# Re-timing of the latent-branch stages, lambda stages and output-gate splits, with a separate square buffer for the second latent norm

A Trainium2 kernel in raw Bass, reviewed for correctness before it was run.

## The reference

~~~python
import math
import jax, jax.numpy as jnp
from jax import lax
import numpy as np
D_MODEL = 2048
BATCH = 1
SEQ = 256
DEPTH = 2
N_META = 16
GRID_W = 64
Q_BLOCK = 128
MIX_WIDTH = D_MODEL
BRANCH_W = MIX_WIDTH // 4
EPS = 1e-6
ROPE_THETA = 500000.0
AXIAL_THETA = 10000.0
A_V_DIM = 128
A_HEADS = BRANCH_W // A_V_DIM
A_QK_DIM = A_V_DIM // 2
A_ROT = A_QK_DIM // 4
B_HEAD_DIM = 128
B_HEADS = BRANCH_W // B_HEAD_DIM
B_KV_HEADS = B_HEADS // 2
C_V_DIM = 128
C_HEADS = BRANCH_W // C_V_DIM
C_NOPE = 128
C_ROPE = 64
C_Q_LORA = 3 * D_MODEL // 16
C_KV_LORA = D_MODEL // 8
POOL_WINDOWS = (2, 4, 8, 16)
D_GROUPS = len(POOL_WINDOWS)
D_GROUP_DIM = BRANCH_W // D_GROUPS
IN_SIZES = (
    A_HEADS * 2 * A_QK_DIM,
    A_HEADS * 2 * A_QK_DIM,
    A_HEADS * A_V_DIM,
    BRANCH_W,
    B_HEADS * B_HEAD_DIM,
    B_KV_HEADS * B_HEAD_DIM,
    B_KV_HEADS * B_HEAD_DIM,
    BRANCH_W,
    C_Q_LORA,
    C_KV_LORA,
    C_ROPE,
    BRANCH_W,
    BRANCH_W,
    BRANCH_W,
)
IN_COLS = sum(IN_SIZES)
kernel_name = 'hybrid_parallel_heads_encoder'
def rms_norm(x, w):
    x32 = x.astype(jnp.float32)
    y = x32 * lax.rsqrt(jnp.mean(x32 * x32, axis=-1, keepdims=True) + EPS)
    return (y * w.astype(jnp.float32)).astype(x.dtype)
def rope_table(pos, dim, theta):
    inv = theta ** (-jnp.arange(0, dim, 2, dtype=jnp.float32) / dim)
    ang = pos.astype(jnp.float32)[:, None] * inv[None, :]
    return jnp.cos(ang), jnp.sin(ang)
def apply_rope(x, cos, sin):
    half = x.shape[-1] // 2
    x1, x2 = x[..., :half], x[..., half:]
    c = cos.astype(x.dtype)
    s = sin.astype(x.dtype)
    return jnp.concatenate([x1 * c - x2 * s, x1 * s + x2 * c], axis=-1)
def softmax32(s, scale):
    return jax.nn.softmax(s.astype(jnp.float32) * scale, axis=-1)
def over_query_blocks(attend, qs):
    meta = tuple(q[:, :N_META] for q in qs)
    def to_blocks(q):
        b, l = q.shape[:2]
        n = (l - N_META) // Q_BLOCK
        return jnp.moveaxis(q[:, N_META:].reshape(b, n, Q_BLOCK, *q.shape[2:]), 1, 0)
    blocks = tuple(to_blocks(q) for q in qs)
    out = lax.map(lambda qb: attend(*qb), blocks)
    out = jnp.moveaxis(out, 0, 1)
    out = out.reshape(out.shape[0], -1, *out.shape[3:])
    return jnp.concatenate([attend(*meta), out], axis=1)
def diff_attention(q_raw, k_raw, v_raw, q_norm_w, k_norm_w, lam_params, subln_w, lambda_init, cos, sin):
    b, l = q_raw.shape[:2]
    q = rms_norm(q_raw.reshape(b, l, A_HEADS, 2, A_QK_DIM), q_norm_w)
    k = rms_norm(k_raw.reshape(b, l, A_HEADS, 2, A_QK_DIM), k_norm_w)
    c, s = cos[:, None, None, :], sin[:, None, None, :]
    q = jnp.concatenate([apply_rope(q[..., :A_ROT], c, s), q[..., A_ROT:]], axis=-1)
    k = jnp.concatenate([apply_rope(k[..., :A_ROT], c, s), k[..., A_ROT:]], axis=-1)
    v = v_raw.reshape(b, l, A_HEADS, A_V_DIM)
    lp = lam_params.astype(jnp.float32)
    lam = jnp.exp(jnp.sum(lp[0] * lp[1])) - jnp.exp(jnp.sum(lp[2] * lp[3])) + lambda_init
    scale = A_QK_DIM ** -0.5
    def attend(qb):
        p = softmax32(jnp.einsum('bqhmd,bkhmd->bhmqk', qb, k), scale)
        w = (p[:, :, 0] - lam * p[:, :, 1]).astype(v.dtype)
        return jnp.einsum('bhqk,bkhd->bqhd', w, v)
    o = over_query_blocks(attend, (q,))
    o = rms_norm(o, subln_w) * (1.0 - lambda_init)
    return o.reshape(b, l, BRANCH_W)
def axial_gqa(q_raw, k_raw, v_raw, q_norm_w, k_norm_w, cos_r, sin_r, cos_c, sin_c):
    b, l = q_raw.shape[:2]
    q = rms_norm(q_raw.reshape(b, l, B_HEADS, B_HEAD_DIM), q_norm_w)
    k = rms_norm(k_raw.reshape(b, l, B_KV_HEADS, B_HEAD_DIM), k_norm_w)
    v = v_raw.reshape(b, l, B_KV_HEADS, B_HEAD_DIM)
    half = B_HEAD_DIM // 2
    def axial(t):
        return jnp.concatenate([
            apply_rope(t[..., :half], cos_r[:, None, :], sin_r[:, None, :]),
            apply_rope(t[..., half:], cos_c[:, None, :], sin_c[:, None, :])], axis=-1)
    q, k = axial(q), axial(k)
    rep = B_HEADS // B_KV_HEADS
    scale = B_HEAD_DIM ** -0.5
    def attend(qb):
        bq, nq = qb.shape[:2]
        qg = qb.reshape(bq, nq, B_KV_HEADS, rep, B_HEAD_DIM)
        p = softmax32(jnp.einsum('bqgrd,bkgd->bgrqk', qg, k), scale).astype(v.dtype)
        return jnp.einsum('bgrqk,bkgd->bqgrd', p, v).reshape(bq, nq, BRANCH_W)
    return over_query_blocks(attend, (q,))
def latent_attention(cq_raw, ckv_raw, kr_raw, q_lat_w, kv_lat_w, w_uq, w_ukv, q_norm_w, k_norm_w, cos, sin):
    b, l = cq_raw.shape[:2]
    c_q = rms_norm(cq_raw, q_lat_w)
    c_kv = rms_norm(ckv_raw, kv_lat_w)
    q = jnp.einsum('blr,rn->bln', c_q, w_uq).reshape(b, l, C_HEADS, C_NOPE + C_ROPE)
    kv = jnp.einsum('blr,rn->bln', c_kv, w_ukv).reshape(b, l, C_HEADS, C_NOPE + C_V_DIM)
    q_nope = rms_norm(q[..., :C_NOPE], q_norm_w[:C_NOPE])
    q_rope = apply_rope(rms_norm(q[..., C_NOPE:], q_norm_w[C_NOPE:]), cos[:, None, :], sin[:, None, :])
    k_nope = rms_norm(kv[..., :C_NOPE], k_norm_w[:C_NOPE])
    v = kv[..., C_NOPE:]
    k_rope = apply_rope(rms_norm(kr_raw, k_norm_w[C_NOPE:]), cos, sin)
    scale = (C_NOPE + C_ROPE) ** -0.5
    def attend(qn, qr):
        s = (jnp.einsum('bqhd,bkhd->bhqk', qn, k_nope).astype(jnp.float32)
             + jnp.einsum('bqhd,bkd->bhqk', qr, k_rope).astype(jnp.float32))
        p = softmax32(s, scale).astype(v.dtype)
        return jnp.einsum('bhqk,bkhd->bqhd', p, v).reshape(qn.shape[0], qn.shape[1], BRANCH_W)
    return over_query_blocks(attend, (q_nope, q_rope))
def multiscale_pool(u, w_group, scale):
    b, l, _ = u.shape
    u32 = u.astype(jnp.float32)
    cs = jnp.concatenate([jnp.zeros((b, 1, BRANCH_W), jnp.float32), lax.cumsum(u32, axis=1)], axis=1)
    t = jnp.arange(l)
    outs = []
    for g, w in enumerate(POOL_WINDOWS):
        lo = jnp.clip(t - w // 2, 0, l)
        hi = jnp.clip(t + w - w // 2, 0, l)
        sl = slice(g * D_GROUP_DIM, (g + 1) * D_GROUP_DIM)
        csg = cs[..., sl]
        cnt = (hi - lo).astype(jnp.float32)[None, :, None]
        mean = (jnp.take(csg, hi, axis=1) - jnp.take(csg, lo, axis=1)) / cnt
        outs.append(mean - u32[..., sl])
    pooled = jnp.stack(outs, axis=2).astype(u.dtype)
    mixed = jnp.einsum('blgc,gcd->blgd', pooled, w_group).reshape(b, l, BRANCH_W)
    return mixed * scale
def hybrid_layer(x, norm_w, w_in, w_out, a_q_norm, a_k_norm, a_lambda, a_subln, b_q_norm, b_k_norm,
                 c_q_lat_norm, c_kv_lat_norm, c_w_uq, c_w_ukv, c_q_norm, c_k_norm, d_w_group, d_scale,
                 lambda_init, tabs):
    cos_a, sin_a, cos_r, sin_r, cos_c, sin_c, cos_m, sin_m = tabs
    h = rms_norm(x, norm_w)
    proj = jnp.einsum('bld,dn->bln', h, w_in)
    split_points = [int(v) for v in np.cumsum(IN_SIZES)[:-1]]
    (aq, ak, av, ag, bq, bk, bv, bg, cq, ckv, ckr, cg, du, dg) = jnp.split(proj, split_points, axis=-1)
    ya = diff_attention(aq, ak, av, a_q_norm, a_k_norm, a_lambda, a_subln, lambda_init, cos_a, sin_a)
    yb = axial_gqa(bq, bk, bv, b_q_norm, b_k_norm, cos_r, sin_r, cos_c, sin_c)
    yc = latent_attention(cq, ckv, ckr, c_q_lat_norm, c_kv_lat_norm, c_w_uq, c_w_ukv, c_q_norm, c_k_norm, cos_m, sin_m)
    yd = multiscale_pool(du, d_w_group, d_scale)
    y = jnp.concatenate([ya * jax.nn.silu(ag), yb * jax.nn.silu(bg),
                         yc * jax.nn.silu(cg), yd * jax.nn.silu(dg)], axis=-1)
    return x + jnp.einsum('bln,nd->bld', y, w_out)
def setup_inputs(seed: int = 0) -> dict:
    key = jax.random.key(seed)
    ks = jax.random.split(key, 24)
    f32 = jnp.float32
    def nrm(k, shape, scale):
        return jax.random.normal(k, shape, f32) * scale
    def gain(k, shape):
        return 1.0 + 0.02 * jax.random.normal(k, shape, f32)
    return {
        'x': nrm(ks[0], (BATCH, SEQ, D_MODEL), 1.0),
        'meta_tokens': nrm(ks[1], (N_META, D_MODEL), 1.0),
        'norm_w': gain(ks[2], (DEPTH, D_MODEL)),
        'w_in': nrm(ks[3], (DEPTH, D_MODEL, IN_COLS), D_MODEL ** -0.5),
        'w_out': nrm(ks[4], (DEPTH, MIX_WIDTH, D_MODEL), MIX_WIDTH ** -0.5),
        'a_q_norm': gain(ks[5], (DEPTH, A_QK_DIM)),
        'a_k_norm': gain(ks[6], (DEPTH, A_QK_DIM)),
        'a_lambda': nrm(ks[7], (DEPTH, 4, A_QK_DIM), 0.1),
        'a_subln': gain(ks[8], (DEPTH, A_V_DIM)),
        'b_q_norm': gain(ks[9], (DEPTH, B_HEAD_DIM)),
        'b_k_norm': gain(ks[10], (DEPTH, B_HEAD_DIM)),
        'c_q_lat_norm': gain(ks[11], (DEPTH, C_Q_LORA)),
        'c_kv_lat_norm': gain(ks[12], (DEPTH, C_KV_LORA)),
        'c_w_uq': nrm(ks[13], (DEPTH, C_Q_LORA, C_HEADS * (C_NOPE + C_ROPE)), C_Q_LORA ** -0.5),
        'c_w_ukv': nrm(ks[14], (DEPTH, C_KV_LORA, C_HEADS * (C_NOPE + C_V_DIM)), C_KV_LORA ** -0.5),
        'c_q_norm': gain(ks[15], (DEPTH, C_NOPE + C_ROPE)),
        'c_k_norm': gain(ks[16], (DEPTH, C_NOPE + C_ROPE)),
        'd_w_group': nrm(ks[17], (DEPTH, D_GROUPS, D_GROUP_DIM, D_GROUP_DIM), D_GROUP_DIM ** -0.5),
        'd_scale': gain(ks[18], (DEPTH, BRANCH_W)),
    }
def reference(x, meta_tokens, norm_w, w_in, w_out, a_q_norm, a_k_norm, a_lambda, a_subln, b_q_norm, b_k_norm,
              c_q_lat_norm, c_kv_lat_norm, c_w_uq, c_w_ukv, c_q_norm, c_k_norm, d_w_group, d_scale):
    b, n_tok, d = x.shape
    rows = n_tok // GRID_W
    l = N_META + n_tok
    h = jnp.concatenate([jnp.broadcast_to(meta_tokens[None].astype(x.dtype), (b, N_META, d)), x], axis=1)
    pos = jnp.arange(l, dtype=jnp.int32)
    cos_a, sin_a = rope_table(pos, A_ROT, ROPE_THETA)
    cos_m, sin_m = rope_table(pos, C_ROPE, ROPE_THETA)
    row_pos = jnp.concatenate([jnp.full((N_META,), -1, jnp.int32),
                               jnp.repeat(jnp.arange(rows, dtype=jnp.int32), GRID_W)])
    col_pos = jnp.concatenate([jnp.arange(N_META, dtype=jnp.int32),
                               jnp.tile(jnp.arange(GRID_W, dtype=jnp.int32), rows)])
    cos_r, sin_r = rope_table(row_pos, B_HEAD_DIM // 2, AXIAL_THETA)
    cos_c, sin_c = rope_table(col_pos, B_HEAD_DIM // 2, AXIAL_THETA)
    tabs = (cos_a, sin_a, cos_r, sin_r, cos_c, sin_c, cos_m, sin_m)
    for i in range(DEPTH):
        lambda_init = 0.8 - 0.6 * math.exp(-0.3 * i)
        h = hybrid_layer(h, norm_w[i], w_in[i], w_out[i], a_q_norm[i], a_k_norm[i], a_lambda[i], a_subln[i],
                         b_q_norm[i], b_k_norm[i], c_q_lat_norm[i], c_kv_lat_norm[i], c_w_uq[i], c_w_ukv[i],
                         c_q_norm[i], c_k_norm[i], d_w_group[i], d_scale[i], lambda_init, tabs)
    return h[:, N_META:]
_drawn_inputs = setup_inputs
def setup_inputs(seed=0):
    import zlib
    import numpy as np
    out = dict(_drawn_inputs(seed))
    spreads = {}
    factors = {'norm_w': 3.504,
     'a_q_norm': 8.0,
     'a_k_norm': 8.0,
     'a_subln': 30.103,
     'b_q_norm': 8.0,
     'b_k_norm': 8.0,
     'c_q_lat_norm': 8.0,
     'c_kv_lat_norm': 8.0,
     'c_q_norm': 8.0,
     'c_k_norm': 8.0,
     'd_scale': 8.0}
    for name, (base, spread) in spreads.items():
        noise = np.random.default_rng([zlib.crc32(name.encode()), seed]).standard_normal(out[name].shape)
        drawn = base * np.exp(spread * noise) if base else spread * noise
        out[name] = __import__('jax').numpy.asarray(drawn.astype(out[name].dtype))
    for name, factor in factors.items():
        out[name] = (out[name] * factor).astype(out[name].dtype)
    return out
~~~

## The kernel before

This version passed the check below.

Parts that the change does not touch are left out, as marked.

~~~python
import math
from contextlib import ExitStack
import numpy as np
from concourse import mybir
D_MODEL, SEQ, DEPTH, N_META, GRID_W = 2048, 256, 2, 16, 64
L = N_META + SEQ
EPS = 1e-6
KT = D_MODEL // 128
CK = 4
CHUNK = CK * 256
N_PAIRS = 23
O_PAIRS = D_MODEL // 256
U_CHUNKS = 5
LEAD_PAIRS = 4
SLOTS = 4 * N_PAIRS + U_CHUNKS + 4 * O_PAIRS
ENTRIES = (SLOTS + 1) // 2
RAW, RING, AHEAD = 3, 4, 3
WARM = 5
K_BLOCKS = [(0, 128), (128, 128), (256, L - 256)]
OFF = dict(aq=0, ak=512, av=1024, ag=1536, bq=2048, bk=2560, bv=2816, bg=3072, cq=3584, ckv=3968,
           ckr=4224, cg=4288, du=4800, dg=5312)
PAIRS = [("cq", 0), ("ckv", 0), ("cqr", 2), ("cg", 0), ("cg", 2), ("du", 0), ("du", 2),
         ("aq", 0), ("ak", 0), ("av", 0), ("ag", 0), ("aq", 2), ("ak", 2), ("av", 2), ("ag", 2),
         ("bk", 0), ("bv", 0), ("bq", 0), ("bg", 0), ("bq", 2), ("bg", 2), ("dg", 0), ("dg", 2)]
PC = dict(norm=0, aq=16, ak=17, sub=18, bq=19, bk=21, cq=23, ckv=26, qn=28, qr=30, kn=31, kr=33, dsc=34)
N_PAR = 38
B_HEAD_AT = (0, 2, 1, 3)
PAIRED = ("bq", "bk", "qn", "kn")
N_MATS = 4 * 128
CC = dict(ident=0, ones=128, halves=256, swap32=384, edge=N_MATS,
          **{name: N_MATS + 64 + L * i
             for i, name in enumerate(("cos_a", "sin_a", "neg_b", "cos_b", "sin_b", "cos_c", "sin_c"))})
N_CONST = N_MATS + 64 + 7 * L
def lambda_init(layer):
    return 0.8 - 0.6 * math.exp(-0.3 * layer)
def pair_slot(p):
    return 4 * p + (U_CHUNKS if p >= LEAD_PAIRS else 0)
def pair_end(layer, p):
    return 6 + p if layer == 0 and p < 2 else pair_slot(p) + 3
def out_end(n):
    return pair_slot(N_PAIRS) + (6 + n if n < 2 else 4 * n + 3)
def first_query(layer):
    return N_META if layer == DEPTH - 1 else 0
def query_tiles(layer):
    q0 = first_query(layer)
    return [(q, min(128, L - q)) for q in range(q0, L, 128)]
def summed_with(layer, i):
    tiles = query_tiles(layer)
    if tiles[-1][1] < 128 and i >= len(tiles) - 2:
        return len(tiles) - 2, len(tiles) - 1
    return i, i
OUT_ORDER = (0, 2, 1, 3)
FIRST_STEP = {("c", 0): (5, 3), ("c", 2): (7, 1), ("a", 0): (10, 2), ("a", 1): (12, 1), ("a", 2): (14, 1),
              ("a", 3): (16, 1), ("b", 0): (19, -1), ("b", 2): (21, 0)}
GATE_LATER = {("cg", 0): 5, ("cg", 1): 4, ("cg", 2): 0, ("cg", 3): 2, ("ag", 0): 0, ("ag", 1): 2, ("ag", 2): 2,
              ("ag", 3): 1, ("bg", 0): 0, ("bg", 1): 2, ("bg", 2): 0, ("bg", 3): 1, ("dg", 0): 0, ("dg", 1): 2,
              ("dg", 2): 0, ("dg", 3): 1}
def score_steps(layer):
    n = len(query_tiles(layer))
    first = {key: pair_slot(p) + more for key, (p, more) in FIRST_STEP.items()}
    return [(s0 + 2 * i, b, h, i) for (b, h), s0 in first.items() for i in range(n)]
AT_TENSOR = dict(chunk=0.5, score=0.515, lat_stat=0.595, xsum=0.6, rope_stat=0.6, sub_stat=0.6, mix=0.605, pv=0.61,
                 p_turn=0.863, v_turn=1.817)
AT_SCALAR = dict(rope_fin=-0.166, lat_fin=0.07, mix_out=0.09, lat_pre=0.097, sub_fin=0.1, rope_pre=0.11,
                 y_split=0.205, xscale=0.283, sub_pre=0.439, x_out=0.55, p_out=0.56, gate=0.574, s_exp=0.579,
                 lift=0.6, up_out=0.705, split=0.71, x_square=0.72, y_gate=0.23, lam_exp=0.793, v_out=1.297)
AT_VECTOR = dict(sq_sum=0.2, rope_mid=0.25, s_max=-0.418, lam_dot=-0.35, sub_fin=-0.345, rope_fin=-0.34, lat_fin=0.055, head_out=0.17,
                 y_split=0.19, pool=0.266, xscale=0.283, gate=0.336, s_scale=0.491, x_out=0.512, rescale=0.55,
                 x_add=0.614, split=0.71, lam_out=0.82, y_gate=0.284)
MOVED = {("split", 1, 56): 0.54, ("lift", 1, 2, 1): 0.49, ("lift", 0, 22, 0): -0.39, ("split", 1, 102): 0.87,
         ("rescale", 0, 20, 1): 1.01, ("split", 1, 101): 0.95}
def make_plan(at_engine):
    plan = []
    def at(slot, stage):
        kind = "y_gate" if stage[:2] == ("y_split", "gate") else stage[0]
        if kind in at_engine:
            plan.append((slot + at_engine[kind] + MOVED.get(stage, 0), len(plan), stage))
    for n in (0, 1):
        plan += [(-11, 2 * n, ("split_half", n)), (-11, 2 * n + 1, ("x_half", n))]
    for s in range(1, AHEAD + 1):
        plan.append((-10 + 2 * s, 0, ("split", 0, s)))
    plan += [(-5, 0, ("x_first", 0, 1)), (-3, 0, ("x_first", 0, 2)), (2.9, 0, ("x_first", 0, 3))]
    for g in range(DEPTH * SLOTS):
        at(g, ("chunk", *divmod(g, SLOTS)))
        if AHEAD < g + AHEAD < DEPTH * SLOTS:
            at(g, ("split", *divmod(g + AHEAD, SLOTS)))
    for l in range(DEPTH):
        g0 = l * SLOTS
        if l == 0:
            for c in range(4):
                at(c + 5, ("x_square", l, c))
            for n in range(3):
                at(n + 7, ("x_add", l, n))
            for n, stage in enumerate(("lam_dot", "lam_exp", "lam_out")):
                at(13 + n, (stage, l))
        at(g0 + (2 if l else 10), ("xsum", l))
        at(g0 + (3 if l else 11), ("xscale", l))
        for p, (kind, i0) in enumerate(PAIRS):
            end = g0 + pair_end(l, p)
            for j in (0, 1):
                at(end, ("lift", l, p, j))
                at(end if l else max(11, end), ("rescale", l, p, j))
                s = end + 1 + j
                if kind in ("aq", "ak"):
                    at(s, ("rope_pre", l, kind, i0 + j, j))
                    at(s, ("rope_stat", l, kind, i0 + j))
                    at(s + 1, ("rope_fin", l, kind, i0 + j))
                elif kind in ("bq", "bk"):
                    if j == 0:
                        at(s, ("rope_pre", l, kind, i0 // 2, None))
                        at(s, ("sq_sum", "rope", l, kind, i0 // 2))
                        at(s, ("rope_mid", l, kind, i0 // 2))
                        at(s + 1, ("rope_stat", l, kind, i0 // 2))
                        at(s + 2, ("rope_fin", l, kind, i0 // 2))
                elif kind in ("av", "bv"):
                    at(s, ("v_turn", l, kind, i0 + j, j))
                    at(s + 1, ("v_out", l, kind, i0 + j))
                elif kind in ("ag", "bg", "cg", "dg"):
                    s = end + 1 + GATE_LATER[(kind, i0 + j)]
                    at(s, ("gate", l, kind, i0 + j, j))
                    if kind == "dg":
                        at(s + 1, ("y_split", "gate", l, kind, i0 + j, j))
                elif kind == "du":
                    at(s, ("pool", l, i0 + j, j))
                    at(s + 1, ("mix", l, i0 + j))
                    at(s + 2, ("mix_out", l, i0 + j))
        s = g0 + pair_slot(3)
        for n, key in enumerate(("cq", "ckv")):
            at(s + n, ("lat_pre", l, key))
            at(s + n, ("sq_sum", "lat", l, key))
            at(s + n + 1, ("lat_stat", l, key))
            at(s + n + 2, ("lat_fin", l, key))
            at(s + 2 + 2 * n, ("y_split", "lat_fin", l, key))
        at(s + 4, ("rope_pre", l, "kr", 0, None))
        at(s + 5, ("rope_stat", l, "kr", 0))
        at(s + 6, ("rope_fin", l, "kr", 0))
        for c in range(U_CHUNKS):
            at(s + 4 + c, ("up_out", l, c))
        posts = [("qn", 0), ("kn", 0), ("qr", 0), ("qn", 1), ("kn", 1), ("qr", 1)]
        for n, (key, i) in enumerate(posts):
            s = g0 + pair_slot(4) + 1 + n
            at(s, ("rope_pre", l, key, i, None))
            if key in PAIRED:
                at(s, ("sq_sum", "rope", l, key, i))
            at(s + 1, ("rope_stat", l, key, i))
            at(s + 2, ("rope_fin", l, key, i))
        last = len(query_tiles(l)) - 1
        for n, (s, b, h, i) in enumerate(score_steps(l)):
            s += g0
            at(s, ("score", l, n))
            at(s + 1, ("s_max", l, n))
            at(s + 1, ("s_exp", l, n))
            at(s + 1, ("s_scale", l, n))
            at(s + 2, ("p_turn", l, n))
            at(s + 3, ("p_out", l, n))
            if i < summed_with(l, i)[1]:
                continue
            at(s + 3, ("pv", l, n))
            if b != "a":
                at(s + 4, ("head_out", l, n))
                at(s + 4, ("y_split", "head_out", l, n))
            elif i == last:
                s = sub_slot(l, n, s + 4)
                at(s, ("sub_pre", l, n))
                at(s, ("sub_stat", l, n))
                at(s + 1, ("sub_fin", l, n))
                at(s + 1, ("y_split", "sub_fin", l, n))
        for n in range(O_PAIRS):
            at(g0 + out_end(n), ("x_out", l, n))
    return [("setup", 0)] + [stage for _, _, stage in sorted(plan)]
def sub_slot(l, n, s):
    taken = set()
    for p, (kind, _) in enumerate(PAIRS):
        if kind in ("aq", "ak", "bq", "bk"):
            taken |= {pair_slot(p) + 4, pair_slot(p) + 5}
    while s - l * SLOTS in taken:
        s += 1
    return s
def build(nc, xt, w_stream, params, lam_rows, consts, out):
    F32, F32R = mybir.dt.float32, mybir.dt.float32r
    ALU, ACT, AX = mybir.AluOpType, mybir.ActivationFunctionType, mybir.AxisListType
    ctx = ExitStack()
    def sb(name, shape, dt=F32):
        return ctx.enter_context(nc.sbuf_tensor(name, shape, dt))
    def bank(name):
        return ctx.enter_context(nc.psum_tensor(name, [128, 512], F32))
    def sem(name):
        return ctx.enter_context(nc.semaphore(name))
# ... lines 189 to 201 left out
    g_st = sb("g_st", [128, 4, L])
    c_st = sb("c_st", [128, 8, L])
    row = sb("row", [128, 2, L + 16])
    sq = sb("sq", [128, 4, L])
    qw = sb("qw", [128, 2, L])
    rn = sb("rn", [128, L])
    tab = sb("tab", [128, 2, L + 16])
    ta, tb = tab[:, 0, :], tab[:, 1, :]
    gate_e = c_st[:, 4, :]
    pooled = sb("pooled", [128, L])
    probs = sb("probs", [128, 2, 2, L])
# ... lines 213 to 217 left out
    stat = sb("stat", [128, 8])
    lam_in = v_st[:, 0, 0:DEPTH * 256]
    lam_sum = sb("lam_sum", [128, DEPTH * 2])
    neg_lam = sb("neg_lam", [128, DEPTH])
    sub_w = sb("sub_w", [128, DEPTH])
    eps_c = sb("eps_c", [128, 1])
    dense = [bank("dense0"), bank("dense1")]
    norm_ps, swap_ps = bank("norm_ps"), bank("swap_ps")
    s_ps = [bank("s_ps0"), bank("s_ps1")]
    t_ps, o_ps = bank("t_ps"), bank("o_ps")
    def const(name, n=L):
        return con[:, CC[name]:CC[name] + n]
    ident, ones, halves = const("ident", 128), const("ones", 128), const("halves", 128)
    swap = {"c": const("swap32", 128)}
    def pcol(l, name, i=0):
        c = l * N_PAR + PC[name] + i
        return par[:, c:c + 1]
    LATENT = {"cq": (0, 3), "ckv": (3, 2)}
    SCALE = {"a": 64 ** -0.5, "b": 128 ** -0.5, "c": 192 ** -0.5}
# ... lines 237 to 280 left out
    UP_TILES = 13
# ... lines 282 to 440 left out
    def y_tile(*source):
# ... lines 442 to 447 left out
        if source[0] == "gate":
            r = rows_of("d", source[3])
            return n, lambda y: y[:, r, t0:L], c_st[:, source[3], t0:L], (gate_done, gate_no[source])
        _, b, h, i = score_steps(l)[source[2]]
        r = rows_of(b, h)
# ... lines 453 to 470 left out
    for stg in vector_plan:
        if stg[0] != "y_split":
            continue
        stg = stg[1:]
# ... lines 475 to 499 left out
    def bank_of(tile):
        if tile in side:
            l, j = side[tile]
            return (t_ps, o_ps)[j] if l is None else (norm_ps, swap_ps)[j]
        return dense[tile % 2]
    def wait_tile(eng, l, kind, a, j):
# ... lines 506 to 510 left out
    def _(sp):
        for n in (0, 1):
            at = slice(CHUNK // 2 * n, CHUNK // 2 * n + CHUNK // 2)
            sp.dma_start(raw[:, 0, at], w_stream[0, :, at]).then_inc(s_first[0] if n else s_half, 16)
            sp.dma_start(x[:, 2 * n:2 * n + 2, :], xt[:, 2 * n:2 * n + 2, :]).then_inc(s_x[0] if n else s_x_half, 16)
        for c in range(1, 4):
            at = slice(CHUNK * (c % 2), CHUNK * (c % 2) + CHUNK)
            sp.dma_start(raw[:, c // 2, at], w_stream[c // 2, :, at]).then_inc(s_first[c], 16)
            if c != 2:
                q = (c + 1) // 2
                sp.dma_start(x[:, 4 * q:4 * q + 4, :], xt[:, 4 * q:4 * q + 4, :]).then_inc(s_x[q], 16)
        for e in range(2, DEPTH * ENTRIES):
            if e >= RAW:
                l, n = divmod(e - RAW, ENTRIES)
                s_last = 2 * n + 1 - (1 if 2 * n + 1 >= u_end else 0)
                if 2 * n + 1 == u_end:
                    s_last = u_end - 1
                sp.wait_ge(lo_ready, l * SLOTS + s_last + 1)
            if e % ENTRIES == 0 and e:
                l = e // ENTRIES
                sp.wait_ge(mixed_ps, 4 * l)
                sp.dma_start(d_w[:, :], consts[:, N_CONST + 512 * l:N_CONST + 512 * l + 512]).then_inc(s_dw, 16)
            sp.dma_start(raw[:, e % RAW, :], w_stream[e, :, :]).then_inc(s_raw[e % RAW], 16)
            if e == 2:
                sp.dma_start(x[:, 12:16, :], xt[:, 12:16, :]).then_inc(s_x[3], 16)
            if e == 5:
                sp.dma_start(con[:, 0:N_MATS], consts[:, 0:N_MATS]).then_inc(s_const, 16)
            if e == 6:
                sp.dma_start(con[:, N_MATS:N_CONST], consts[:, N_MATS:N_CONST]).then_inc(s_tab, 16)
                sp.dma_start(lam_in, lam_rows).then_inc(s_lam, 16)
                sp.dma_start(d_w[:, :], consts[:, N_CONST:N_CONST + 512]).then_inc(s_dw, 16)
        q0 = first_query(DEPTH - 1)
        for n in range(O_PAIRS):
            sp.wait_ge(xt_taken, 2 * O_PAIRS * (DEPTH - 1) + 2 * n + 2)
            sp.dma_start(out[:, 2 * n:2 * n + 2, :], x[:, 2 * n:2 * n + 2, q0:L]).then_inc(s_stored, 16)
        sp.wait_ge(s_stored, 16 * O_PAIRS)
    @block.tensor
    def _(pe):
        def warm_up(_):
            pe.wait_ge(warm_zero, 1)
            for _ in range(WARM):
                nc.tensor.matmul(s_ps[0][:, 0:L], g_st[:, 0, 0:128], g_st[:, 1, :], start=True, stop=True)
        def three(ps, whi, wlo, xhi, xlo, first, last):
            nc.tensor.matmul(ps, whi, xhi, start=first, stop=False)
            nc.tensor.matmul(ps, whi, xlo, start=False, stop=False)
            return nc.tensor.matmul(ps, wlo, xhi, start=False, stop=last)
        def bank_for(tile):
            if tile in side:
# ... lines 559 to 563 left out
                else:
                    last = [st for st in swap_list if st[1] == l][-1]
                    pe.wait_ge(takes_swap[last[0]], swap_taken_value(last))
            elif tile >= 2:
                before_it = tile - 2 if tile - 2 not in side else tile - 4
# ... lines 569 to 614 left out
        def up_chunk(l, c, hi, lo):
            if c == 0:
                pe.wait_ge(y_ready, y_count[(l, "cq")])
            if c == 3:
                pe.wait_ge(y_ready, y_count[(l, "ckv")])
# ... lines 620 to 650 left out
        def xsum(l):
            pe.wait_ge(acc_ready, 1 + KT * l)
            pe.wait_ge(s_const, 16)
            norm_free("xsum", l)
            nc.tensor.matmul(norm_ps[:, 0:L], ones, acc[:, :], start=True, stop=True).then_inc(stat_done, 1)
        def rope_stat(l, key, i):
            branch, _ = rope[key]
            t0 = rope_from(l, key)
            if key in PAIRED:
                pe.wait_ge(summed, sum_no[("rope", l, key, i)])
            else:
                pe.wait_ge(pre_done, pre_no[("rope_pre", l, key, i)])
            norm_free("rope_stat", l, key, i)
            sums = nc.tensor.matmul(norm_ps[:, t0:L], halves, sq[:, 2 * parity("rope_stat", l, key, i), t0:L],
                                    start=True, stop=True)
            if branch == "c":
                swap_free("rope_stat", l, key, i)
                sums = nc.tensor.matmul(swap_ps[:, t0:L], swap[branch],
                                        qw[:, parity("rope_stat", l, key, i), t0:L], start=True, stop=True)
            sums.then_inc(stat_done, 1)
        def lat_stat(l, key):
            pe.wait_ge(summed, sum_no[("lat", l, key)])
            norm_free("lat_stat", l, key)
            nc.tensor.matmul(norm_ps[:, 0:L], ones, sq[:, 0, :], start=True, stop=True).then_inc(stat_done, 1)
        def v_turn(l, kind, i, j):
            pe.wait_ge(scaled, scaled_of(l, kind, i))
            swap_free("v_turn", l, kind, i, j)
            for b, (t, n) in enumerate(K_BLOCKS):
                mm = nc.tensor.transpose(swap_ps[0:n, 128 * b:128 * b + 128], row[:, j, 8 + t:8 + t + n], ident)
            mm.then_inc(turned_v, 1)
        def mix(l, g):
            pe.wait_ge(pooled_ready, 4 * l + g + 1)
            if g == 0:
                pe.wait_ge(s_dw, 16 * (l + 1))
            swap_free("mix", l, g)
            nc.tensor.matmul(swap_ps[:, 0:L], d_w[:, 128 * g:128 * g + 128], pooled[:, :],
                             start=True, stop=True).then_inc(mixed_ps, 1)
        def score(l, n):
            _, branch, h, i = score_steps(l)[n]
            q, nq = query_tiles(l)[i]
            k = step_no[(l, n)]
            for key, hh in needs_of(branch, h):
# ... lines 693 to 697 left out
            else:
                k0 = h if branch == "c" else 0
                parts = [(q_st[:, h, :], k_st[:, k0, :]), (q_st[:, h + 1, :], k_st[:, k0 + 1, :])]
            if branch == "c":
                parts.append((c_st[:, 6 + h // 2, :], c_st[:, 5, :]))
            for n_part, (queries, keys) in enumerate(parts):
                for m in (0, 1):
                    half = slice(64 * m, 64 * m + 64)
                    mm = nc.tensor.matmul(s_ps[m][0:nq, 0:L], queries[half, q:q + nq], keys[half, :],
                                          start=n_part == 0, stop=n_part == len(parts) - 1)
            mm.then_inc(scores_ready, 1)
        def p_turn(l, n):
# ... lines 710 to 715 left out
            for m in range(1 if branch == "a" else 2):
                if m and o_before[k]:
                    pe.wait_ge(o_taken, o_before[k])
                for b, (t, nk) in enumerate(K_BLOCKS):
                    mm = nc.tensor.transpose(turned(m, b, nk, nq),
                                             probs[0:nq, k % 2, m, t:t + nk], ident[0:nq, 0:nq])
            mm.then_inc(turned_p, 1)
        def pv(l, n):
# ... lines 724 to 733 left out
            for m in range(1 if branch == "a" else 2):
                vh = m if branch == "b" else h + m
                c = q if branch == "a" else max(nq, 128) * m
                for b in range(len(K_BLOCKS)):
                    mm = nc.tensor.matmul(o_ps[:, c:c + nq], v_st[:, b, 128 * vh:128 * vh + 128],
                                          p_t[:, m, b, 0:nq], start=b == 0, stop=b == 2)
            mm.then_inc(pv_done, 1)
        def sub_stat(l, n):
            pe.wait_ge(pre_done, pre_no[("sub_pre", l, n)])
            norm_free("sub_stat", l, n)
            t0 = first_query(l)
            nc.tensor.matmul(norm_ps[:, t0:L], ones, sq[:, 2 * parity("sub_stat", l, n), t0:L],
                             start=True, stop=True).then_inc(stat_done, 1)
        run = dict(setup=warm_up, chunk=chunk, xsum=xsum, rope_stat=rope_stat, lat_stat=lat_stat, v_turn=v_turn, mix=mix,
                   score=score, p_turn=p_turn, pv=pv, sub_stat=sub_stat)
        for stage, *what in tensor_plan:
# ... lines 750 to 752 left out
    def _(act):
# ... lines 754 to 809 left out
        def lift(l, p, j):
            kind, i0 = PAIRS[p]
            ps = wait_tile(act, l, "in", p, j)
            if not uses_row(kind):
# ... lines 814 to 817 left out
            else:
                prev = previous_row(l, p)
                if prev:
# ... lines 821 to 828 left out
                    elif pk[1] == "g":
                        act.wait_ge(gate_done, gate_no[("gate", prev[0], pk, i, j)])
            signal(nc.scalar.activation(tile_place(l, p, j), ps[:, 0:L - tile_from(l, kind)], ACT.Copy), lifted,
                   scaled_no[(l, p, j)])
        def up_out(l, c):
            for j in range(up_tiles(c)):
# ... lines 835 to 839 left out
                elif c == 2:
                    out_, free = c_st[:, 6 + j, q0:L], (scores_ready, store_free(l, "c", "q", j))
                elif c == 3:
                    out_, free = k_st[:, j, :], (scores_ready, store_free(l, "c", "k", j))
# ... lines 844 to 849 left out
                signal(nc.scalar.activation(out_, src, ACT.Copy), up_taken, UP_TILES * l + up_no(c, j))
        def buffers_free(*stage):
            stats, fins = halves_free(*stage)
            if stats > 0:
                act.wait_ge(stat_done, stats)
            if fins:
                act.wait_ge(fin_done, fins)
        def rope_pre(l, key, i, j):
# ... lines 858 to 861 left out
                    act.wait_ge(scaled, scaled_of(l, key, 2 * i + t))
            elif key not in ("qn", "kn", "qr"):
                act.wait_ge(scaled, scaled_of(l, key, i))
            buffers_free("rope_stat", l, key, i)
            half = parity("rope_stat", l, key, i)
            if key in PAIRED:
                signal(nc.scalar.activation(sq[:, 2 * half:2 * half + 2, t0:L], pair_source(key, i)[:, :, t0:L],
                                            ACT.Square), pre_done, pre_no[("rope_pre", l, key, i)])
                return
            src = rope_source(key, i, j)[:, t0:L]
            square = nc.scalar.activation(sq[:, 2 * half, t0:L], src, ACT.Square)
            if branch:
                link(square)
                square = nc.scalar.activation(qw[:, half, t0:L], src, ACT.Copy, scale=pcol(l, key))
            signal(square, pre_done, pre_no[("rope_pre", l, key, i)])
        def lat_pre(l, key):
            k0, n = LATENT[key]
            act.wait_ge(scaled, scaled_no[(l, 2, 0) if key == "cq" else (l, 1, 1)])
            buffers_free("lat_stat", l, key)
            signal(nc.scalar.activation(sq[:, 0:n, :], c_st[:, k0:k0 + n, :], ACT.Square), pre_done,
                   pre_no[("lat_pre", l, key)])
        def sub_pre(l, n):
            t0 = first_query(l)
            act.wait_ge(pv_done, sums_before[step_no[(l, n)] + 1])
            buffers_free("sub_stat", l, n)
            signal(nc.scalar.activation(sq[:, 2 * parity("sub_stat", l, n), t0:L], o_ps[:, t0:L], ACT.Square), pre_done,
                   pre_no[("sub_pre", l, n)])
        def inverse_root(stat_stage, fin_stage, width, t0, out_):
            n = norm_order[stat_stage]
            act.wait_ge(stat_done, n + 1)
            if fins_before[fin_stage]:
                act.wait_ge(fin_done, fins_before[fin_stage])
            link(nc.scalar.activation(rn[:, t0:L], norm_ps[:, t0:L], ACT.Ln, scale=1.0 / width, bias=eps_c[:, 0:1]))
            signal(nc.scalar.activation(out_, rn[:, t0:L], ACT.Exp, scale=-0.5), rn_ready, n + 1)
        def xscale(l):
            if l:
                act.wait_ge(scaled, 2 * N_PAIRS * l)
            inverse_root(("xsum", l), ("xscale", l), D_MODEL, 0, rinv[:, :])
# ... lines 900 to 902 left out
        def lat_fin(l, key):
            k0, n = LATENT[key]
            inverse_root(("lat_stat", l, key), ("lat_fin", l, key), 128 * n, 0, rn[:, :])
        def sub_fin(l, n):
            t0 = first_query(l)
            inverse_root(("sub_stat", l, n), ("sub_fin", l, n), 128, t0, rn[:, t0:L])
        def y_split(*source):
            n, out_, src, ready = y_tile(*source)
            l = source[1]
# ... lines 912 to 916 left out
            signal(nc.scalar.activation(out_(y_hi), src, ACT.Copy), y_hi_done, n)
        def gate(l, kind, i, j):
            t0 = gate_from(l)
            n = gate_no[("gate", l, kind, i, j)]
            act.wait_ge(scaled, scaled_of(l, kind, i))
            act.wait_ge(y_ready, y_count[(l, "ckv")])
# ... lines 923 to 935 left out
        def mix_out(l, g):
            n = 4 * l + g + 1
            act.wait_ge(mixed_ps, n)
            act.wait_ge(y_ready, y_count[(l, "ckv")])
            signal(nc.scalar.activation(c_st[:, g, :], swap_ps[:, 0:L], ACT.Copy, scale=pcol(l, "dsc", g)), mixed, n)
        def s_exp(l, n):
            k = step_no[(l, n)]
# ... lines 943 to 977 left out
    def _(dve):
# ... lines 979 to 1007 left out
        def x_add(l, n):
            a = square_store(0)
            dve.wait_ge(sq_x, n + 2)
            link(nc.vector.tensor_tensor(a, a, square_store(n + 1), ALU.add))
            if n < 2:
                return
            link(nc.vector.tensor_tensor(a[:, 0:2, :], a[:, 0:2, :], a[:, 2:4, :], ALU.add))
            signal(nc.vector.tensor_tensor(acc[:, :], a[:, 0, :], a[:, 1, :], ALU.add), acc_ready, 1)
        def lam_dot(_):
            dve.wait_ge(s_lam, 16)
            for l in range(DEPTH):
                v = lam_in.rearrange("p (l a b d) -> p l a b d", l=DEPTH, a=2, b=2)
                for a in (0, 1):
                    link(nc.vector.tensor_tensor(ta[:, 0:64], v[:, l, a, 0, :], v[:, l, a, 1, :], ALU.mult))
                    link(nc.vector.reduce_sum(lam_sum[:, 2 * l + a:2 * l + a + 1], ta[:, 0:64], AX.X))
            signal(nc.vector.memset(stat[:, :], 0.0), lam_ready, 1)
        def lam_out(_):
            dve.wait_ge(lam_exp, 1)
            for l in range(DEPTH):
                li = lambda_init(l)
                c = slice(l, l + 1)
                link(nc.vector.tensor_tensor(neg_lam[:, c], lam_sum[:, 2 * l + 1:2 * l + 2],
                                             lam_sum[:, 2 * l:2 * l + 1], ALU.subtract))
                link(nc.vector.tensor_scalar(neg_lam[:, c], neg_lam[:, c], -li, None, ALU.add))
                link(nc.vector.tensor_scalar(sub_w[:, c], pcol(l, "sub"), 1.0 - li, None, ALU.mult))
        def x_tile(l, kt):
            n = KT * (l - 1) + kt
            dve.wait_ge(sq_x, 4 + n + 1)
            if kt == 0:
                dve.wait_ge(stat_done, norm_order[("xsum", l - 1)] + 1)
                add = nc.vector.tensor_copy(acc[:, :], sq[:, 0, :])
            else:
                add = nc.vector.tensor_tensor(acc[:, :], acc[:, :], sq[:, kt % 2, :], ALU.add)
            signal(add, acc_ready, 1 + n + 1)
            x_lo(l, kt)
        def x_lo(l, kt):
# ... lines 1044 to 1048 left out
        def x_out(l, n):
            t0 = first_query(l)
            for j in (0, 1):
                kt = 2 * n + j
                ps = wait_tile(dve, l, "out", n, j)
                signal(nc.vector.tensor_tensor(x[:, kt, t0:L], x[:, kt, t0:L], ps[:, 0:L - t0], ALU.add),
                       xt_taken, KT * l + kt + 1)
            if l < DEPTH - 1:
# ... lines 1057 to 1059 left out
            g = l * SLOTS + s
            e, half = entry(l, s)
            n = chunk_size(s)
            dve.wait_ge(hi_ready, g + 1)
            signal(nc.vector.tensor_tensor(w_lo[:, g % RING, 0:n], raw[:, e % RAW, CHUNK * half:CHUNK * half + n],
                                           w_hi[:, g % RING, 0:n].bitcast(F32), ALU.subtract), lo_ready, g + 1)
        def rescale(l, p, j):
            dve.wait_ge(lifted, scaled_no[(l, p, j)])
            out_ = tile_place(l, p, j)
            dve.wait_ge(rn_ready, norm_order[("xsum", l)] + 1)
            signal(nc.vector.tensor_tensor(out_, out_, rinv[:, tile_from(l, PAIRS[p][0]):L], ALU.mult), scaled,
                   scaled_no[(l, p, j)])
        def sq_sum(what, l, key, i=None):
            n = sum_no[(what, l, key) if i is None else (what, l, key, i)]
            if what == "lat":
                dve.wait_ge(pre_done, pre_no[("lat_pre", l, key)])
                if key == "cq":
                    link(nc.vector.tensor_tensor(sq[:, 1, :], sq[:, 1, :], sq[:, 2, :], ALU.add))
                signal(nc.vector.tensor_tensor(sq[:, 0, :], sq[:, 0, :], sq[:, 1, :], ALU.add), summed, n)
                return
            t0, half = rope_from(l, key), parity("rope_stat", l, key, i)
            dve.wait_ge(pre_done, pre_no[("rope_pre", l, key, i)])
            a, b = sq[:, 2 * half, t0:L], sq[:, 2 * half + 1, t0:L]
            signal(nc.vector.tensor_tensor(a, a, b, ALU.add), summed, n)
        def rope_mid(l, key, i):
            t0 = rope_from(l, key)
            n = L - t0
            out_, t = pair_target(key, i)[:, :, t0:L], tab[:, :, t0:L]
            tables = con[:, CC["neg_b"]:CC["neg_b"] + 3 * L].rearrange("p (a t) -> p a t", a=3)
            x1, x2 = (twice(row[:, j, 8 + t0:8 + L], n) for j in (0, 1))
            free = max(store_free(l, "b", key[-1], 2 * i + j) for j in (0, 1))
            if free:
                dve.wait_ge(scores_ready, free)
            link(nc.vector.scalar_tensor_tensor(t, x1, pcol(l, key, 0), tables[:, 1:3, t0:L], ALU.mult, ALU.mult))
            signal(nc.vector.scalar_tensor_tensor(out_, x2, pcol(l, key, 1), tables[:, 0:2, t0:L],
                                                  ALU.mult, ALU.mult), rotated, mid_no[(l, key, i)])
            link(nc.vector.tensor_tensor(out_, out_, t, ALU.add))
        def pair_fin(l, key, i):
            t0 = rope_from(l, key)
            out_ = pair_target(key, i)[:, :, t0:L]
            dve.wait_ge(rn_ready, norm_order[("rope_stat", l, key, i)] + 1)
            if key in ("bq", "bk"):
                last = nc.vector.tensor_tensor(out_, out_, twice(rn[:, t0:L], L - t0), ALU.mult)
            else:
                for j in (0, 1):
                    o = out_[:, j, :]
                    last = nc.vector.scalar_tensor_tensor(o, o, pcol(l, key, j), rn[:, t0:L], ALU.mult, ALU.mult)
                    if j == 0:
                        link(last)
            signal(last, fin_done, fin_no[("rope_fin", l, key, i)])
        def rope_fin(l, key, i):
            if key in PAIRED:
# ... lines 1112 to 1116 left out
            if branch:
# ... lines 1118 to 1120 left out
                if branch == "a":
                    dve.wait_ge(pre_done, pre_no[("rope_pre", l, key, i)])
                    partner = ta[:, t0:L]
                    link(nc.vector.stream_shuffle(partner, qw[:, half, t0:L], [d ^ 8 for d in range(32)]))
                else:
                    dve.wait_ge(stat_done, norm_order[("rope_stat", l, key, i)] + 1)
                link(nc.vector.tensor_tensor(ta[:, t0:L], partner, sin, ALU.mult))
                link(nc.vector.tensor_tensor(tb[:, t0:L], qw[:, half, t0:L], cos, ALU.mult))
                link(nc.vector.tensor_tensor(tb[:, t0:L], tb[:, t0:L], ta[:, t0:L], ALU.add))
                if branch == "a":
                    free = store_free(l, branch, key[-1], i)
                    if free:
                        dve.wait_ge(scores_ready, free)
            dve.wait_ge(rn_ready, norm_order[("rope_stat", l, key, i)] + 1)
            last = nc.vector.tensor_tensor(out_, tb[:, t0:L], rn[:, t0:L], ALU.mult)
            signal(last, fin_done, fin_no[("rope_fin", l, key, i)])
        def y_split(*source):
            n, out_, src, _ = y_tile(*source)
            dve.wait_ge(y_hi_done, n)
            signal(nc.vector.tensor_tensor(out_(y_lo), src, out_(y_hi).bitcast(F32), ALU.subtract), y_ready, n)
        def lat_fin(l, key):
            k0, n = LATENT[key]
            dve.wait_ge(rn_ready, norm_order[("lat_stat", l, key)] + 1)
            for k in range(k0, k0 + n):
                ins = nc.vector.scalar_tensor_tensor(c_st[:, k, :], c_st[:, k, :], pcol(l, key, k - k0), rn[:, :],
                                                     ALU.mult, ALU.mult)
                if k < k0 + n - 1:
                    link(ins)
            signal(ins, fin_done, fin_no[("lat_fin", l, key)])
# ... lines 1150 to 1157 left out
        def head_out(l, n):
# ... lines 1159 to 1162 left out
            signal(nc.vector.tensor_tensor(pair_view(yt, nq), pair_view(o_ps, nq), g_st[:, h:h + 2, q:q + nq],
                                           ALU.mult), o_taken, o_before[k] + 1)
        def gate(l, kind, i, j):
            t0 = gate_from(l)
            n = gate_no[("gate", l, kind, i, j)]
# ... lines 1168 to 1225 left out
        for stage, *what in vector_plan:
            if stage in ("rope_mid", "rope_fin") and not waited[0]:
                dve.wait_ge(s_tab, 16)
                waited[0] = True
            if stage in run:
                run[stage](*what)
    ctx.close()
def constants():
# ... lines 1234 to 1250 left out
    cols = np.concatenate([np.arange(N_META), np.tile(np.arange(GRID_W), SEQ // GRID_W)])
# ... lines 1252 to 1269 left out
B_HALVES = [list(range(a, a + 32)) + list(range(a + 64, a + 96)) for a in (0, 32)]
def pack_weights(w_in, w_out, uq, ukv):
    stream = np.zeros((DEPTH * ENTRIES, 128, 2, CHUNK), w_in.dtype)
    for l in range(DEPTH):
        wi = w_in[l].reshape(KT, 128, -1)
        wo = w_out[l].reshape(KT, 128, -1)[[0, 1, 2, 3] + [4 + h for h in B_HEAD_AT] + list(range(8, KT))]
        n = l * 2 * ENTRIES
        def add(block):
            nonlocal n
            b = block.transpose(1, 0, 2).reshape(128, -1)
# ... lines 1280 to 1335 left out
def kernel(**inputs):
# ... lines 1337 to 1349 left out
    args = [nc.dram_tensor(f"{n}_dram", a.shape, mybir.dt.from_np(a.dtype), kind="ExternalInput").ap()
            for n, a in arrays.items()]
    out = nc.dram_tensor("out_dram", (128, KT, SEQ), mybir.dt.float32, kind="ExternalOutput").ap()
# ... lines 1353 to 1357 left out
~~~

## The change

The change loosens the static schedule of each layer. The second head pair of the latent branch is normalised two slots later and scored two slots later, the last gate splits move back one slot, and the lambda computation moves forward with its DMA issued one entry earlier. The second latent norm now keeps its squares in `sq[:, 1:3]`. ScalarE can then start on it once VectorE has summed the first latent's squares, without waiting for TensorE to read that sum.

~~~diff
--- before.py
+++ after.py
@@ -49,9 +49,9 @@
     if tiles[-1][1] < 128 and i >= len(tiles) - 2:
         return len(tiles) - 2, len(tiles) - 1
     return i, i
 OUT_ORDER = (0, 2, 1, 3)
-FIRST_STEP = {("c", 0): (5, 3), ("c", 2): (7, 1), ("a", 0): (10, 2), ("a", 1): (12, 1), ("a", 2): (14, 1),
+FIRST_STEP = {("c", 0): (5, 3), ("c", 2): (7, 3), ("a", 0): (10, 2), ("a", 1): (12, 1), ("a", 2): (14, 1),
               ("a", 3): (16, 1), ("b", 0): (19, -1), ("b", 2): (21, 0)}
 GATE_LATER = {("cg", 0): 5, ("cg", 1): 4, ("cg", 2): 0, ("cg", 3): 2, ("ag", 0): 0, ("ag", 1): 2, ("ag", 2): 2,
               ("ag", 3): 1, ("bg", 0): 0, ("bg", 1): 2, ("bg", 2): 0, ("bg", 3): 1, ("dg", 0): 0, ("dg", 1): 2,
               ("dg", 2): 0, ("dg", 3): 1}
@@ -91,9 +91,9 @@
                 at(c + 5, ("x_square", l, c))
             for n in range(3):
                 at(n + 7, ("x_add", l, n))
             for n, stage in enumerate(("lam_dot", "lam_exp", "lam_out")):
-                at(13 + n, (stage, l))
+                at(10 + n, (stage, l))
         at(g0 + (2 if l else 10), ("xsum", l))
         at(g0 + (3 if l else 11), ("xscale", l))
         for p, (kind, i0) in enumerate(PAIRS):
             end = g0 + pair_end(l, p)
@@ -118,9 +118,9 @@
                 elif kind in ("ag", "bg", "cg", "dg"):
                     s = end + 1 + GATE_LATER[(kind, i0 + j)]
                     at(s, ("gate", l, kind, i0 + j, j))
                     if kind == "dg":
-                        at(s + 1, ("y_split", "gate", l, kind, i0 + j, j))
+                        at(s + 2, ("y_split", "gate", l, kind, i0 + j, j))
                 elif kind == "du":
                     at(s, ("pool", l, i0 + j, j))
                     at(s + 1, ("mix", l, i0 + j))
                     at(s + 2, ("mix_out", l, i0 + j))
@@ -137,9 +137,9 @@
         for c in range(U_CHUNKS):
             at(s + 4 + c, ("up_out", l, c))
         posts = [("qn", 0), ("kn", 0), ("qr", 0), ("qn", 1), ("kn", 1), ("qr", 1)]
         for n, (key, i) in enumerate(posts):
-            s = g0 + pair_slot(4) + 1 + n
+            s = g0 + pair_slot(4) + 1 + n + (2 if i else 0)
             at(s, ("rope_pre", l, key, i, None))
             if key in PAIRED:
                 at(s, ("sq_sum", "rope", l, key, i))
             at(s + 1, ("rope_stat", l, key, i))
@@ -533,12 +533,12 @@
             sp.dma_start(raw[:, e % RAW, :], w_stream[e, :, :]).then_inc(s_raw[e % RAW], 16)
             if e == 2:
                 sp.dma_start(x[:, 12:16, :], xt[:, 12:16, :]).then_inc(s_x[3], 16)
             if e == 5:
+                sp.dma_start(lam_in, lam_rows).then_inc(s_lam, 16)
                 sp.dma_start(con[:, 0:N_MATS], consts[:, 0:N_MATS]).then_inc(s_const, 16)
             if e == 6:
                 sp.dma_start(con[:, N_MATS:N_CONST], consts[:, N_MATS:N_CONST]).then_inc(s_tab, 16)
-                sp.dma_start(lam_in, lam_rows).then_inc(s_lam, 16)
                 sp.dma_start(d_w[:, :], consts[:, N_CONST:N_CONST + 512]).then_inc(s_dw, 16)
         q0 = first_query(DEPTH - 1)
         for n in range(O_PAIRS):
             sp.wait_ge(xt_taken, 2 * O_PAIRS * (DEPTH - 1) + 2 * n + 2)
@@ -670,9 +670,10 @@
             sums.then_inc(stat_done, 1)
         def lat_stat(l, key):
             pe.wait_ge(summed, sum_no[("lat", l, key)])
             norm_free("lat_stat", l, key)
-            nc.tensor.matmul(norm_ps[:, 0:L], ones, sq[:, 0, :], start=True, stop=True).then_inc(stat_done, 1)
+            nc.tensor.matmul(norm_ps[:, 0:L], ones, sq[:, 0 if key == "cq" else 1, :],
+                             start=True, stop=True).then_inc(stat_done, 1)
         def v_turn(l, kind, i, j):
             pe.wait_ge(scaled, scaled_of(l, kind, i))
             swap_free("v_turn", l, kind, i, j)
             for b, (t, n) in enumerate(K_BLOCKS):
@@ -876,10 +877,14 @@
             signal(square, pre_done, pre_no[("rope_pre", l, key, i)])
         def lat_pre(l, key):
             k0, n = LATENT[key]
             act.wait_ge(scaled, scaled_no[(l, 2, 0) if key == "cq" else (l, 1, 1)])
-            buffers_free("lat_stat", l, key)
-            signal(nc.scalar.activation(sq[:, 0:n, :], c_st[:, k0:k0 + n, :], ACT.Square), pre_done,
+            if key == "cq":
+                buffers_free("lat_stat", l, key)
+            else:
+                act.wait_ge(summed, sum_no[("lat", l, "cq")])
+            first = 0 if key == "cq" else 1
+            signal(nc.scalar.activation(sq[:, first:first + n, :], c_st[:, k0:k0 + n, :], ACT.Square), pre_done,
                    pre_no[("lat_pre", l, key)])
         def sub_pre(l, n):
             t0 = first_query(l)
             act.wait_ge(pv_done, sums_before[step_no[(l, n)] + 1])
@@ -1074,9 +1079,12 @@
             if what == "lat":
                 dve.wait_ge(pre_done, pre_no[("lat_pre", l, key)])
                 if key == "cq":
                     link(nc.vector.tensor_tensor(sq[:, 1, :], sq[:, 1, :], sq[:, 2, :], ALU.add))
-                signal(nc.vector.tensor_tensor(sq[:, 0, :], sq[:, 0, :], sq[:, 1, :], ALU.add), summed, n)
+                    last = nc.vector.tensor_tensor(sq[:, 0, :], sq[:, 0, :], sq[:, 1, :], ALU.add)
+                else:
+                    last = nc.vector.tensor_tensor(sq[:, 1, :], sq[:, 1, :], sq[:, 2, :], ALU.add)
+                signal(last, summed, n)
                 return
             t0, half = rope_from(l, key), parity("rope_stat", l, key, i)
             dve.wait_ge(pre_done, pre_no[("rope_pre", l, key, i)])
             a, b = sq[:, 2 * half, t0:L], sq[:, 2 * half + 1, t0:L]
~~~

## The check

The check is the build for the chip, then a run in the instruction-level simulator with its race detector on. The run must end, and the outputs must be finite and agree with the reference within bounds. The ways it can end:

A. it passes
B. a data race: two accesses to the same memory (SBUF, PSUM or DRAM) that nothing orders, a PSUM bank conflict among them
C. a semaphore race: a wait that different increments can meet, or an increment or clear that is not ordered with a wait and can change what the wait sees
D. deadlock or hang: instructions wait on each other for ever, whether the build finds the cycle, the simulator stops, or the run times out
E. NaN or inf turns up in an output or on the way
F. wrong values: finite, but they differ from the reference by more than the check allows
G. a read of memory that was never written or still holds another tile's data, or an access out of bounds
H. the build refuses the kernel: no space, an operand or instruction that the hardware rules do not allow, or a check of the builder such as low-precision accumulation
I. the chip stops the program with an error

## The review, before the run

Stage order on each engine comes from sorting slot plus offset, so every moved stage has to be re-sorted against its new neighbours.

**Latent squares: safe.**
- `cq` writes `sq[0:3]`. VectorE folds 2 into 1 and 1 into 0, and TensorE reads `sq[0]`.
- `ckv` now writes `sq[1:3]` after `act.wait_ge(summed, sum_no[("lat", l, "cq")])`, when both rows are dead. It sums into `sq[1]`, and TensorE reads `sq[1]`.
- The next writer of `sq` is `rope_pre` of `kr`, at ScalarE slot 16.11. ScalarE's `lat_fin` of `ckv` at 15.07 has already waited for that statistic. This holds even if `halves_free`, which is not shown, still assumes `ckv` uses only half 0.

**Lambda: safe.**
- The DMA is now issued after `lo_ready >= 6`, that is after the split at slot 2.71. `lam_dot` runs at 9.65, `lam_exp` at 11.79 and `lam_out` at 12.82.
- These keep their order. `ta` has no rope user before slot 16.

**Gate splits: safe.**
- They move to slots 95, 97, 99 and 100. The first output chunk that needs them is at 97 + 6 = 103.
- ScalarE offsets (0.205, then 0.23) and VectorE offsets (0.19, then 0.284) keep the same relative order, so the `y_hi_done` and `y_ready` numbering agrees.

**Scores of ("c", 2): safe.** They move to 36, 38 and 40. The `a` scores start at 47. The next write of `q_st[2:4]` comes from pair 11, whose end is slot 52.

**Posts for i = 1: least trusted.**
- `pair_slot(4)` is 21, so `qr` 1 (n = 5) has s = 21 + 1 + 5 + 2 = 29.
- Its `rope_stat` is on TensorE at 30.6. Its VectorE `rope_fin` is at 31 − 0.34 = 30.66. Before the change these were 28.6 and 28.66.
- This stage uses `swap_ps`: `if branch == "c": swap_free(...)`, then a matmul into `swap_ps`. VectorE reads it in `rope_fin`.
- The du pair 5 has `pair_slot(5)` = 25 and end 28. `pool(0)` is on VectorE at 29.266, `mix(0)` on TensorE at 30.605, and `pool(1)` on VectorE at 30.266.

The TensorE order is therefore `rope_stat(qr,1)` and then `mix(0)`, both writing `swap_ps`. `mix` calls `swap_free("mix", l, g)`, so `mix(0)` must wait until `rope_fin(qr,1)` has read the bank. The only completion signal shown in that stage is `fin_done` at its end.

The VectorE order is now `pool(0)` 29.266, `pool(1)` 30.266, `rope_fin(qr,1)` 30.66. `pooled` is a single `[128, L]` buffer and `mix` reads `pooled[:, :]` for every group. So `pool(1)` cannot overwrite it until `mix(0)` has run. The body of `pool` is not shown, but the earlier version passed the race detector with this one buffer, so such a wait, most likely on `mixed_ps`, must be there.

The cycle is:
- VectorE `pool(1)` waits for TensorE `mix(0)`.
- `mix(0)` waits for VectorE `rope_fin(qr,1)`.
- `rope_fin(qr,1)` is queued behind `pool(1)` on the same in-order engine.

Before the change, `rope_fin(qr,1)` ran at 28.66, ahead of `pool(0)`, so the same waits were satisfiable. No `MOVED` entry touches these stages. Layer 0 already reaches the cycle.

If either wait were missing, the result would be a race on `pooled` or `swap_ps`. The old version's pass makes that unlikely.

Shapes, dtypes and numerics are unchanged apart from the row index of `sq`.

Chances: A 8%, B 4%, C 1%, D 84%, E 0.5%, F 1%, G 0.5%, H 0.5%, I 0.5%.

Forecast: D.

## The result

The version deadlocked.

~~~text
DeadlockException: Deadlock detected!
simulate(): machine quiescent with 41 timeline(s) still parked — deadlock:
  core 0 I-102: parked on SemWait { wait: SyncWait { sync_type: semaphore, id: 123, ant_name: Some("lo_ready"), wait_mode: sem_ge_imm, wait_value: Some(35), wait_reg: None }, receive_overhead_ns: 0 }
  core 0 I-11511: parked on SemWait { wait: SyncWait { sync_type: semaphore, id: 143, ant_name: Some("mixed_ps"), wait_mode: sem_ge_imm, wait_value: Some(1), wait_reg: None }, receive_overhead_ns: 7 }
  core 0 I-11513: parked on DeviceAcquire { device: Engine { engine: DVE, component: WAIT_STAGE }, role: OTHER, parts: DeviceParts { mask: 65535, mode: 0 } }
  core 0 I-1200: parked on DeviceAcquire { device: Engine { engine: PE, component: WAIT_STAGE }, role: OTHER, parts: DeviceParts { mask: 65535, mode: 0 } }
  core 0 I-1200: parked on SemWait { wait: SyncWait { sync_type: semaphore, id: 137, ant_name: Some("fin_done"), wait_mode: sem_ge_imm, wait_value: Some(9), wait_reg: None }, receive_overhead_ns: 29 }
  core 0 I-1202: parked on DeviceAcquire { device: Engine { engine: PE, component: WAIT_STAGE }, role: OTHER, parts: DeviceParts { mask: 65535, mode: 0 } }
  core 0 I-1203: parked on DeviceAcquire { device: Engine { engine: PE, component: WAIT_STAGE }, role: OTHER, parts: DeviceParts { mask: 65535, mode: 0 } }
  core 0 I-1204: parked on DeviceAcquire { device: Engine { engine: PE, component: WAIT_STAGE }, role: OTHER, parts: DeviceParts { mask: 65535, mode: 0 } }
  core 0 I-1205: parked on DeviceAcquire { device: Engine { engine: PE, component: WAIT_STAGE }, role: OTHER, parts: DeviceParts { mask: 65535, mode: 0 } }
  core 0 I-1206: parked on DeviceAcquire { device: Engine { engine: PE, component: WAIT_STAGE }, role: OTHER, parts: DeviceParts { mask: 65535, mode: 0 } }
  core 0 I-1207: parked on DeviceAcquire { device: Engine { engine: PE, component: WAIT_STAGE }, role: OTHER, parts: DeviceParts { mask: 65535, mode: 0 } }
  core 0 I-1209: parked on DeviceAcquire { device: Engine { engine: PE, component: WAIT_STAGE }, role: OTHER, parts: DeviceParts { mask: 65535, mode: 0 } }
  core 0 I-1215: parked on DeviceAcquire { device: Engine { engine: PE, component: WAIT_STAGE }, ro
~~~

## The repair

A later version passed the same check. Against the failing version:

~~~diff
--- before.py
+++ after.py
@@ -130,19 +130,19 @@
             at(s + n, ("sq_sum", "lat", l, key))
             at(s + n + 1, ("lat_stat", l, key))
             at(s + n + 2, ("lat_fin", l, key))
             at(s + 2 + 2 * n, ("y_split", "lat_fin", l, key))
         at(s + 4, ("rope_pre", l, "kr", 0, None))
         at(s + 5, ("rope_stat", l, "kr", 0))
         at(s + 6, ("rope_fin", l, "kr", 0))
         for c in range(U_CHUNKS):
             at(s + 4 + c, ("up_out", l, c))
-        posts = [("qn", 0), ("kn", 0), ("qr", 0), ("qn", 1), ("kn", 1), ("qr", 1)]
+        posts = [("qn", 0), ("kn", 0), ("qr", 0), ("qr", 1), ("qn", 1), ("kn", 1)]
         for n, (key, i) in enumerate(posts):
             s = g0 + pair_slot(4) + 1 + n + (2 if i else 0)
             at(s, ("rope_pre", l, key, i, None))
             if key in PAIRED:
                 at(s, ("sq_sum", "rope", l, key, i))
             at(s + 1, ("rope_stat", l, key, i))
             at(s + 2, ("rope_fin", l, key, i))
         last = len(query_tiles(l)) - 1
         for n, (s, b, h, i) in enumerate(score_steps(l)):
~~~

## Why

The fault is `s = g0 + pair_slot(4) + 1 + n + (2 if i else 0)`, applied to the order `("qn", 1), ("kn", 1), ("qr", 1)`. It moves the VectorE stage `rope_fin(qr,1)` from before the first pooling stage to after the second.

**Slots in layer 0.** `pair_slot(4)` is 21 and `("qr", 1)` has n = 5, so s = 29. Its `rope_stat` on TensorE is at 30 + 0.6 = 30.6. Its VectorE `rope_fin` is at 31 − 0.34 = 30.66. The first du pair has `pair_slot(5)` = 25 and end 28. That puts `pool` of group 0 at 29.266, `pool` of group 1 at 30.266 and `mix` of group 0 at 30.605.

**Order on each engine.**
- VectorE: `pool(0)` 29.266, `rope_fin(kn,1)` 29.66, `pool(1)` 30.266, `rope_fin(qr,1)` 30.66.
- TensorE: `rope_stat(qr,1)` 30.6, `mix(0)` 30.605.

**Waits.**
- `rope_stat(qr,1)` fills `swap_ps` under `if branch == "c"`. `mix(0)` wants the same bank and calls `swap_free("mix", l, g)`. VectorE frees the bank in `rope_fin(qr,1)`, which signals `fin_done`.
- Among the stages whose bodies are shown, `fin_done` is signalled in the order cq, ckv, kr, qn 0, kn 0, qr 0, qn 1, kn 1, qr 1. The ninth is `qr,1`, so TensorE's I-1200, parked on `fin_done` at 9, fits `mix(0)`.
- `pool(1)` would overwrite the single `pooled` buffer, which `mix(0)` reads as `pooled[:, :]`. It therefore waits for `mixed_ps` at 1.
- `rope_fin(qr,1)` stands behind `pool(1)` in VectorE's in-order queue.

So `pool(1)` waits for `mix(0)`, `mix(0)` waits for `rope_fin(qr,1)`, and that stage cannot start behind `pool(1)`.

The SP wait on `lo_ready` at 35 is a consequence. The weight split for slot 33 is at 30.71 on VectorE, after the stuck stage, so `lo_ready` stops at 33.

Before the change `rope_fin(qr,1)` stood at 28.66, ahead of `pool(0)`, and the same waits could be met.

**The repair.** It changes only the order of `posts`, to `("qr", 1), ("qn", 1), ("kn", 1)`. Now `("qr", 1)` has n = 3 and s = 27, so its `rope_stat` is at 28.6 and its `rope_fin` at 28.66, ahead of `pool(0)` again. The stages that move late are `qn 1` (`rope_fin` at 29.66) and `kn 1` (30.66). These are paired keys whose finish, `pair_fin`, reads `rn` and not `swap_ps`. That they stay out of `swap_ps` depends on their `branch` entry in the `rope` table, which is left out, but the repaired run passed. This removes the cycle and keeps every wait, so it is a cure. The `(2 if i else 0)` term stays, but `qr 1` is back at its old slot, while `qn 1` and `kn 1` stand three slots later than before the change.

The rest of the change (`FIRST_STEP`, the lambda stages and their DMA, the gate splits, the `sq` rows of the second latent) remains in the passing version and has nothing to do with the deadlock.

**What is not settled.** The bodies of `pool` and `swap_free` are left out. The tool line for I-11511 does not name its engine, and ScalarE's `mix_out(0)` also waits for `mixed_ps` at 1. I-11513, parked at the DVE wait stage, suggests that I-11511 is VectorE's. The slot order, the value 9 and the passing reorder all agree with the cycle above.

## On a chip

It would hang on the chip too: the waits are real semaphore waits, and the Trainium skill's page "PSUM — Partial Sum Buffer" gives VectorE a strict FIFO queue with TensorE's matmuls completing in program order. The skill's "Debugging Trainium Hangs" names an unsatisfiable set of semaphore waits as a usual cause of a hang, which ends in an execution timeout.

## The review in hindsight

The forecast was right in both the letter and the cause. The deciding step was to re-sort the moved stages against their neighbours on each engine: "The VectorE order is now `pool(0)` 29.266, `pool(1)` 30.266, `rope_fin(qr,1)` 30.66." It then followed the two shared single buffers, `swap_ps` and `pooled`, to the waits that had to guard them.

The wait inside `pool` was inferred from the earlier version's pass, because that body is left out, and the `mixed_ps` line in the tool message agrees with it. Counting the `fin_done` signals in the stages shown up to `qr,1` gives nine, the value at which TensorE was parked, so the review's claim about `mix(0)` matches as well. The stages it cleared all survive in the passing version.

## What to carry to other kernels

When a static schedule moves a stage, re-sort it on every engine it runs on and list the stages it has crossed there. For each crossed stage that now stands ahead of the moved one, ask whether it waits, through another engine, for something the moved stage must signal; for each that now stands behind, ask the reverse. An in-order queue turns such a link into a cycle even though no line that waits has changed. Single buffers and single PSUM banks shared by unrelated branches, such as `pooled` and `swap_ps` here, are where such links hide. If stages of one group must move later, try giving the late places to those that do not hold the shared bank, and then check the new order against the other shared buffers in the same way.
